# Program-order Vector engine over the two gated-merge loops, with the gate-row pipeline one step deeper and the low-half split deferred

A Trainium2 kernel in Tile, reviewed for correctness before it was run.

## The reference

~~~python
import jax, jax.numpy as jnp
from jax import lax
import numpy as np
D_MODEL = 2048
BATCH = 1
SEQ = 512
DEPTH = 1
D_A = D_MODEL // 2
HEAD_SIZE = 64
N_HEADS_A = D_A // HEAD_SIZE
LORA_W = 64
LORA_A = 64
D_B = D_MODEL // 2
CONV_GROUPS = 16
CONV_WIDTH = 3
N_BRANCH = 2
RMS_EPS = 1e-6
GN_EPS = 64e-5
COLS_A = 3 * D_A + LORA_W + LORA_A
OFF_ZA = COLS_A
OFF_B = OFF_ZA + D_A
OFF_GATE = OFF_B + 4 * D_B
N_IN = OFF_GATE + N_BRANCH * D_MODEL
kernel_name = "hybrid_rwkv7_shortconv_gated_merge"
def rms_norm(x, g):
    xf = x.astype(jnp.float32)
    y = xf * lax.rsqrt(jnp.mean(xf * xf, axis=-1, keepdims=True) + RMS_EPS)
    return (y * g.astype(jnp.float32)).astype(x.dtype)
def shift_time(u, n):
    return jnp.pad(u, ((0, 0), (n, 0), (0, 0)))[:, : u.shape[1]]
def wkv7_scan(r, decay, k, v, kk, b):
    def step(S, inp):
        r_t, w_t, k_t, v_t, kk_t, b_t = inp
        sa = jnp.einsum('bhvk,bhk->bhv', S, -kk_t)
        S = (S * w_t[:, :, None, :]
             + sa[..., None] * b_t[:, :, None, :]
             + v_t[..., None] * k_t[:, :, None, :])
        y_t = jnp.einsum('bhvk,bhk->bhv', S, r_t)
        return S, y_t
    xs = (jnp.swapaxes(r, 0, 1), jnp.swapaxes(decay, 0, 1), jnp.swapaxes(k, 0, 1),
          jnp.swapaxes(v, 0, 1), jnp.swapaxes(kk, 0, 1), jnp.swapaxes(b, 0, 1))
    bsz, _, nh, n = r.shape
    S0 = jnp.zeros((bsz, nh, n, n), jnp.float32)
    _, y = lax.scan(step, S0, xs)
    return jnp.swapaxes(y, 0, 1)
def rwkv7_mix(pa, w0, w2, a0, a2, k_k, k_a, r_k, lnx_g, lnx_b):
    bsz, t, _ = pa.shape
    pa = pa.astype(jnp.float32)
    r = pa[..., :D_A]
    k = pa[..., D_A:2 * D_A]
    v = pa[..., 2 * D_A:3 * D_A]
    xw = pa[..., 3 * D_A:3 * D_A + LORA_W]
    xa = pa[..., 3 * D_A + LORA_W:]
    f = lambda p: p.astype(jnp.float32)
    w_log = -jax.nn.softplus(-(f(w0) + jnp.tanh(xw) @ f(w2))) - 0.5
    decay = jnp.exp(-jnp.exp(w_log))
    a = jax.nn.sigmoid(f(a0) + xa @ f(a2))
    hs = (bsz, t, N_HEADS_A, HEAD_SIZE)
    kk = (k * f(k_k)).reshape(hs)
    kk = kk / jnp.maximum(jnp.sqrt(jnp.sum(kk * kk, axis=-1, keepdims=True)), 1e-12)
    k = k * (1.0 + (a - 1.0) * f(k_a))
    r_h, k_h, v_h = r.reshape(hs), k.reshape(hs), v.reshape(hs)
    b_h = kk * a.reshape(hs)
    y = wkv7_scan(r_h, decay.reshape(hs), k_h, v_h, kk, b_h)
    mu = jnp.mean(y, axis=-1, keepdims=True)
    var = jnp.mean(jnp.square(y - mu), axis=-1, keepdims=True)
    y = ((y - mu) * lax.rsqrt(var + GN_EPS)).reshape(bsz, t, D_A) * f(lnx_g) + f(lnx_b)
    bonus = jnp.sum(r_h * k_h * f(r_k), axis=-1, keepdims=True) * v_h
    return y + bonus.reshape(bsz, t, D_A)
def short_conv_mix(pb, conv_w):
    bg = pb[..., :D_B]
    cg = pb[..., D_B:2 * D_B]
    hb = pb[..., 2 * D_B:]
    u = cg * hb
    y = conv_w[0] * shift_time(u, 2) + conv_w[1] * shift_time(u, 1) + conv_w[2] * u
    return bg * y
def setup_inputs(seed: int = 0) -> dict:
    key = jax.random.key(seed)
    ks = jax.random.split(key, 24)
    L, D = DEPTH, D_MODEL
    nrm = lambda k, s, sc: jax.random.normal(k, s, jnp.float32) * sc
    return {
        "x": nrm(ks[0], (BATCH, SEQ, D), 1.0),
        "c": nrm(ks[1], (BATCH, D), 1.0),
        "ada_w": nrm(ks[2], (L, D, 3 * D), 0.5 * D ** -0.5),
        "ada_b": nrm(ks[3], (L, 3 * D), 0.01),
        "pre_gain": 1.0 + nrm(ks[4], (L, D), 0.05),
        "post_gain": 1.0 + nrm(ks[5], (L, D), 0.05),
        "w_in": nrm(ks[6], (L, D, N_IN), D ** -0.5),
        "mu_shift": jax.random.uniform(ks[7], (L, COLS_A), jnp.float32),
        "w0": nrm(ks[8], (L, D_A), 1.0),
        "w2": nrm(ks[9], (L, LORA_W, D_A), 0.5 * LORA_W ** -0.5),
        "a0": nrm(ks[10], (L, D_A), 0.5),
        "a2": nrm(ks[11], (L, LORA_A, D_A), 0.5 * LORA_A ** -0.5),
        "k_k": 0.85 + nrm(ks[12], (L, D_A), 0.05),
        "k_a": 1.0 + nrm(ks[13], (L, D_A), 0.05),
        "r_k": nrm(ks[14], (L, N_HEADS_A, HEAD_SIZE), 0.1),
        "lnx_gain": 1.0 + nrm(ks[15], (L, D_A), 0.05),
        "lnx_bias": nrm(ks[16], (L, D_A), 0.01),
        "conv_w": nrm(ks[17], (L, CONV_WIDTH, D_B), CONV_WIDTH ** -0.5),
        "p_a": nrm(ks[18], (L, D_A, D), D_A ** -0.5),
        "p_b": nrm(ks[19], (L, D_B, D), D_B ** -0.5),
        "w_out": nrm(ks[20], (L, D, D), D ** -0.5),
    }
def reference(x, c, ada_w, ada_b, pre_gain, post_gain, w_in, mu_shift, w0, w2, a0, a2,
              k_k, k_a, r_k, lnx_gain, lnx_bias, conv_w, p_a, p_b, w_out):
    D = D_MODEL
    c_act = jax.nn.silu(c)
    for l in range(DEPTH):
        mod = c_act @ ada_w[l] + ada_b[l]
        shift = mod[:, None, :D]
        scale = mod[:, None, D:2 * D]
        gate = mod[:, None, 2 * D:]
        h = rms_norm(x, pre_gain[l]) * (1.0 + scale) + shift
        proj = h @ w_in[l]
        pa = proj[..., :COLS_A]
        pa = pa + (shift_time(pa, 1) - pa) * mu_shift[l]
        z_a = proj[..., OFF_ZA:OFF_B]
        pb = proj[..., OFF_B:OFF_B + 3 * D_B]
        z_b = proj[..., OFF_B + 3 * D_B:OFF_GATE]
        g_a = proj[..., OFF_GATE:OFF_GATE + D]
        g_b = proj[..., OFF_GATE + D:]
        y_a = rwkv7_mix(pa, w0[l], w2[l], a0[l], a2[l], k_k[l], k_a[l], r_k[l],
                        lnx_gain[l], lnx_bias[l]).astype(x.dtype)
        y_a = (y_a * jax.nn.silu(z_a)) @ p_a[l]
        y_b = (short_conv_mix(pb, conv_w[l]) * jax.nn.silu(z_b)) @ p_b[l]
        m = jax.nn.sigmoid(g_a) * y_a + jax.nn.sigmoid(g_b) * y_b
        o = m @ w_out[l]
        x = x + gate * rms_norm(o, post_gain[l])
    return x
_drawn_inputs = setup_inputs
def setup_inputs(seed=0):
    import zlib
    import numpy as np
    out = dict(_drawn_inputs(seed))
    spreads = {}
    factors = {'ada_b': 4.421,
     'post_gain': 3.69,
     'w2': 3.985,
     'k_k': 36.959,
     'k_a': 4.656,
     'lnx_gain': 6.495,
     'lnx_bias': 51.062}
    for name, (base, spread) in spreads.items():
        noise = np.random.default_rng([zlib.crc32(name.encode()), seed]).standard_normal(out[name].shape)
        drawn = base * np.exp(spread * noise) if base else spread * noise
        out[name] = __import__('jax').numpy.asarray(drawn.astype(out[name].dtype))
    for name, factor in factors.items():
        out[name] = (out[name] * factor).astype(out[name].dtype)
    return out
~~~

## The kernel before

This version passed the check below.

Parts that the change does not touch are left out, as marked.

~~~python
import math
from contextlib import ExitStack
import concourse.bass as bass
import concourse.tile as tile
from concourse import mybir
from concourse._compat import with_exitstack
F32 = mybir.dt.float32
F32R = mybir.dt.float32r
I32 = mybir.dt.int32
AF = mybir.ActivationFunctionType
ALU = mybir.AluOpType
PSUM = bass.MemoryType.PSUM
DRAM = bass.MemoryType.DRAM
P = 128
T = 512
D = 2048
KT = D // P
DA = 1024
NP = DA // P
NH = 2
HS = 64
C = 64
NC = T // C
HB = C // 2
RMS_EPS = 1e-6
GN_EPS = 64e-5
NQ = D // T
NG4 = 4
DECAY = math.exp(-0.5)
MAGIC = 0x5F3759DF
WAIT = dict(w=9.41, a=1.49, k=5.88, kk=8.64, g0=9.5, g=2.2, inv=80.0, p=2.0, y=2.0, t=1.3, z=1.3, u=2.0,
            s=4.4, n=25.0, b=12.0, b2=6.0)
STEP = 0.66
URGENT = 3000
T_R, T_K, T_V, T_LORA, T_ZA, T_BG, T_CG, T_HB, T_ZB, T_GA, T_GB = 0, 8, 16, 24, 25, 33, 41, 49, 57, 65, 81
NT_IN = 97
PRM = {}
# ... lines 38 to 42 left out
NPRM = _n
NY = 3
NYC = 10
NM = 42
NGB, NGA = 16, 14
BANKS = dict(mm=2, pg=2, pc=2, py=1, sm=1)
NR = 4
NTMP = 7
RAW = 4
GROUPS = ((0, 1, 0, 4), (0, 2, 4, 16), (1, 1, 0, 4), (2, 2, 0, 16), (4, 2, 0, 12), (6, 2, 0, 12), (4, 4, 12, 16),
          (8, 4, 0, 12), (12, 4, 0, 12))
NX = 3
NFULL = 2
KREST = 8
NXY = 0
FIRST = (T_R, T_K, T_V, T_LORA) + tuple(t + i for i in range(NX) for t in (T_CG, T_HB, T_BG, T_ZB))
NADA = 6
NOPEN = 3
NSEQ = 2
COST = dict(c=2.36, m=1.1, h=1.0, hi=0.68, lo=1.35, dve=0.72, pool=1.35, rate=380e3, lag=2.2, begin=25.0, late=3.6,
            ahead=0.7)
ALL = {getattr(mybir.EngineType, e) for e in ("PE", "DVE", "Activation", "Pool", "SP")}
@with_exitstack
def trunk(ctx: ExitStack, tc: tile.TileContext, xT_d, x_d, prm_d, crow_d, ada1_d, ada2_d, rows_d, w_d, lora_d, pa_d, pb_d,
          wo_d, out_d):
    nc = tc.nc
    V, A, G, TE, S = nc.vector, nc.scalar, nc.gpsimd, nc.tensor, nc.sync
    cst = ctx.enter_context(tc.tile_pool(name="cst", bufs=1))
    hp = ctx.enter_context(tc.tile_pool(name="hp", bufs=1))
    wp = ctx.enter_context(tc.tile_pool(name="wp", bufs=1))
    ev = ctx.enter_context(tc.tile_pool(name="ev", bufs=1))
    yp = ctx.enter_context(tc.tile_pool(name="yp", bufs=NY))
    dp = ctx.enter_context(tc.tile_pool(name="dp", bufs=2, space=DRAM))
    psp = {"mm": ctx.enter_context(tc.tile_pool(name="psp", bufs=1, space=PSUM))}
    psp["pg"] = psp["mm"]
    def bank(tag, name, n=T):
        return psp[tag].tile([P, T], F32, tag=tag, bufs=BANKS[tag], name=name)[:, 0:n]
    def yslot(name, dt=F32, pool=yp):
        return pool.tile([P, T], dt, tag="ys", name=name)
    prm = cst.tile([P, NPRM], F32, name="prm")
# ... lines 83 to 86 left out
    ident = cst.tile([P, P], F32, name="ident")
    G.memset(ident, 1.0)
    G.affine_select(ident, ident, [[-1, P]], ALU.is_equal, 0.0, base=0, channel_multiplier=1)
    ones = cst.tile([P, C], F32, name="ones")
    G.memset(ones, 1.0)
    hsum = ev.tile([P, T], F32, tag="cv", bufs=1, name="hsum")[:, 0:P]
# ... lines 93 to 95 left out
    hsumr = cst.tile([P, P], F32R, name="hsumr")
    V.tensor_copy(hsumr, hsum)
    gmask = cst.tile([P, P], F32, name="gmask")
# ... lines 99 to 103 left out
    twoid = cst.tile([P, C], F32, name="twoid")
    V.tensor_copy(twoid[0:C, :], ident[0:C, 0:C])
    V.tensor_copy(twoid[C:P, :], ident[C:P, C:P])
    omu = cst.tile([P, 25], F32, name="omu")
    V.tensor_scalar(omu, pc("mu", 0, 25), -1.0, 1.0, ALU.mult, ALU.add)
    hw0 = cst.tile([P, 16], F32, name="hw0")
    V.tensor_scalar(hw0, pc("w0", 0, 16), 0.5, None, ALU.mult)
    oka = cst.tile([P, 8], F32, name="oka")
    V.tensor_scalar(oka, pc("ka", 0, 8), -1.0, 1.0, ALU.mult, ALU.add)
    def hslot(name, dt=F32R):
        return hp.tile([P, T], dt, tag="h", bufs=2 * KT, name=name)
    hH, hL = [None] * KT, [None] * KT
    def rsqrt(y, s, u, it=3):
        V.tensor_scalar(y.bitcast(I32), s.bitcast(I32), 1, None, ALU.logical_shift_right)
        V.tensor_scalar(y.bitcast(I32), y.bitcast(I32), -1, MAGIC, ALU.mult, ALU.add)
        for _ in range(it):
# ... lines 120 to 122 left out
    def split(H, L, src, eng=G):
        A.activation(H, src, AF.Copy)
        eng.tensor_tensor(L, src, H.bitcast(F32), ALU.subtract)
    def quarter(src, name):
        raw = wp.tile([P, 4, P], F32, tag="raw", bufs=RAW, name=f"raw_{name}")
        S.dma_start(raw, src)
        H = wp.tile([P, 4, P], F32R, tag="wH", bufs=4, name=f"wH_{name}")
        L = wp.tile([P, 4, P], F32R, tag="wL", bufs=4, name=f"wL_{name}")
# ... lines 131 to 136 left out
    def product(ps, src, rH, rL, name):
        n = len(rH)
        for q in range(n // 4):
            H, L = quarter(src(q), f"{name}_{q}")
# ... lines 141 to 143 left out
    def drive(stream, sides):
        now = 0.0
        with tc.manual_schedule(engines={mybir.EngineType.PE}):
            while stream or sides:
                for sd in list(sides):
                    while sd in sides and sd[1] <= now:
                        try:
                            with tc.high_priority(offset=sd[2]):
# ... lines 152 to 159 left out
                if stream:
                    try:
                        next(stream)
                    except StopIteration:
                        stream = None
                now += STEP
    def evac_z(ps, name):
        th = ev.tile([P, T], F32, tag="th", bufs=1, name=f"th_{name}")
        A.activation(th, ps, AF.Tanh, scale=0.5)
        o = yslot(name)
        V.scalar_tensor_tensor(o, th, 1.0, ps, ALU.add, ALU.mult)
        return o
    cs = cst.tile([P, KT], F32, name="cs")
    A.activation(cs, pc("c", 0, KT), AF.Tanh, scale=0.5)
    V.scalar_tensor_tensor(cs, cs, 1.0, pc("c", 0, KT), ALU.add, ALU.mult)
    V.tensor_scalar(cs, cs, 0.5, None, ALU.mult)
    first = {}
    mixers = ExitStack()
    gp = mixers.enter_context(tc.tile_pool(name="gp", bufs=4))
    for i in range(1 + NX):
        g4 = gp.tile([P, 4, T], F32, tag="Gm", name=f"firsts{i}")
        first.update({t: g4[:, k, :] for k, t in enumerate(FIRST[4 * i:4 * i + 4])})
    yb_s = dp.tile([NP, P, T], F32, tag="yb", bufs=1, name="yb_s")
    hold = {}
    def use_cg(i, ps):
        cg = ev.tile([P, T], F32, tag="cv", bufs=1, name=f"cg{i}")
        A.activation(cg, ps, AF.Copy)
        hold["cg", i] = cg
    def use_hb(i, ps):
        u = ev.tile([P, T], F32, tag="u", bufs=1, name=f"u{i}")
        V.tensor_tensor(u, ps, hold.pop(("cg", i)), ALU.mult)
        v = ev.tile([P, T], F32, tag="cv", bufs=1, name=f"cv{i}")
        A.activation(v, u, AF.Copy, scale=pc("cw", 16 + i))
        V.scalar_tensor_tensor(v[:, 1:T], u[:, 0:T - 1], pc("cw", 8 + i), v[:, 1:T], ALU.mult, ALU.add)
        V.scalar_tensor_tensor(v[:, 2:T], u[:, 0:T - 2], pc("cw", i), v[:, 2:T], ALU.mult, ALU.add)
# ... lines 195 to 197 left out
    def use_zb(i, ps):
        yb = evac_z(ps, f"yb{i}")
        V.scalar_tensor_tensor(yb, hold.pop(("cv", i)), 0.5, yb, ALU.mult, ALU.mult)
        S.dma_start(yb_s[i], yb)
    USES = ((T_CG, use_cg), (T_HB, use_hb), (T_BG, use_bg), (T_ZB, use_zb))
    with tc.tile_pool(name="ap", bufs=1) as ap, tc.tile_pool(name="psa", bufs=1, space=PSUM) as psa:
        order = tc.manual_schedule(engines=ALL)
        order.__enter__()
        xT = [hslot(f"x{k}", F32) for k in range(KT)]
        crow = ap.tile([P, D], F32, tag="ada", bufs=NADA, name="crow")[0:1, :]
        A.dma_start(crow, crow_d)
        ada, accs = {}, {}
        def fetch(j, parts=(0, 1)):
            for i in parts:
                ada[j, i] = ap.tile([P, D], F32, tag="ada", bufs=NADA, name=f"ada{j}_{i}")
# ... lines 213 to 220 left out
        def load():
            k0, n, ts = blocks[len(raws)]
            raw = wp.tile([P, 4, P], F32, tag="raw", bufs=RAW, name=f"fraw{k0}_{ts[0]}")
# ... lines 224 to 228 left out
        def halve():
            k0, n, ts = blocks[len(loaded)]
            raw, at = raws[len(loaded)]
            H = wp.tile([P, 4, P], F32R, tag="wH", bufs=4, name=f"fH{k0}_{ts[0]}")
            L = wp.tile([P, 4, P], F32R, tag="wL", bufs=4, name=f"fL{k0}_{ts[0]}")
# ... lines 234 to 238 left out
        orow = ap.tile([P, P], F32, name="orow")[0:1, :]
        G.memset(orow, 1.0)
        ab1 = ap.tile([P, KT], F32, name="ab1")
        V.tensor_scalar(ab1, pc("ab", KT, KT), 1.0, None, ALU.add)
        V.tensor_tensor(ab1, ab1, pc("pre", 0, KT), ALU.mult)
        cth = ap.tile([P, D], F32, tag="ada", bufs=NADA, name="cth")[0:1, :]
        A.activation(cth, crow, AF.Tanh, scale=0.5)
        V.scalar_tensor_tensor(crow, cth, 1.0, crow, ALU.add, ALU.mult)
        csr = psa.tile([P, D], F32, name="csr")
        def columns(j, i):
            if i == 0:
                accs[j] = ap.tile([P, 2], F32, tag="acc", bufs=3, name=f"acc{j}")
            V.scalar_tensor_tensor(ada[j, i], ada[j, i], 0.5, csr, ALU.mult, ALU.mult, accum_out=accs[j][:, i:i + 1])
        xs, md = {}, {}
        def scales(j):
            md[j] = ap.tile([P, 2], F32, tag="md", bufs=3, name=f"md{j}")
            A.activation(md[j][:, 1:2], accs[j][:, 1:2], AF.Identity, bias=ab1[:, j:j + 1], scale=pc("pre", j))
            A.activation(md[j][:, 0:1], accs[j][:, 0:1], AF.Identity, bias=pc("ab", j))
        def modulate(j, rstd):
            xs[j] = ap.tile([P, T], F32, tag="t", bufs=3, name=f"xs{j}")
# ... lines 259 to 261 left out
        def lower(j):
            V.scalar_tensor_tensor(hL[j], xs.pop(j), md[j][:, 0:1], hH[j].bitcast(F32), ALU.add, ALU.subtract)
        pss = bank("mm", "pss")
        for k in range(KT):
            sq = ap.tile([P, T], F32, tag="t", bufs=3, name=f"sq{k}")
# ... lines 267 to 272 left out
        sums = ap.tile([P, T], F32, tag="t", bufs=3, name="sums")
        A.activation(sums, pss, AF.Copy)
        pst = bank("pg", "pst", 4)
        for i in range(4):
            TE.matmul(pst[:, i:i + 1], sums[:, i * P:(i + 1) * P], ones[:, 0:1], start=True, stop=True)
        columns(0, 0)
        ms = ap.tile([P, 3, 4], F32, name="ms")
        V.tensor_scalar(ms[:, 0], pst, 1.0 / (32 * D), RMS_EPS, ALU.mult, ALU.add)
        rsqrt(ms[:, 1], ms[:, 0], ms[:, 2])
        rsb = ap.tile([P, 4, P], F32, tag="t", bufs=3, name="rsb")
        V.tensor_copy(rsb, ms[:, 1].unsqueeze(2).to_broadcast([P, 4, P]))
        psr = bank("mm", "psr")
        for i in range(4):
            TE.matmul(psr[:, i * P:(i + 1) * P], rsb[:, i, :], ident, start=True, stop=True)
# ... lines 287 to 291 left out
        rstd = ap.tile([P, T], F32, name="rstd")
# ... lines 293 to 318 left out
        def pump():
            while True:
                b = len(loaded)
                if b < len(blocks) and b - 4 < done and come.get(b, 1e9) <= now:
                    halve()
                    clk["act"] = max(clk["act"], now) + COST["hi"]
                    clk["pool"] = max(clk["act"], clk["pool"]) + COST["lo"]
                    cut[b] = clk["pool"]
                elif len(raws) < len(blocks) and len(raws) < len(loaded) + RAW:
                    load()
                    come[len(raws) - 1] = land(4 * P * P * 4)
                elif prep and begins(prep[0]) <= now + COST["ahead"]:
                    w, j = prep.pop(0)
                    clk["dve"] = max(begins((w, j)), now - 0.3) + COST[w[0]]
                    if w == "m":
# ... lines 334 to 350 left out
        def evict(t, k0, ps):
            if k0 == 0:
                A.activation(first[t], ps, AF.Copy)
                clk["act"] = max(clk["act"], now) + COST["hi"]
                return
# ... lines 356 to 359 left out
            else:
                c = ap.tile([P, T], F32, tag="s", bufs=3, name=f"fs{k0}_{t}")
                A.activation(c, ps, AF.Copy)
                G.tensor_tensor(first[t], first[t], c, ALU.add)
                clk["act"] = max(clk["act"], now) + COST["hi"]
                clk["pool"] = p
        count = 0
        while units or opened:
            pump()
            u = next((u for u in opened if ready.get(u[3] + u[5], 1e9) <= now and u[3] + u[5] not in
                      [e[1] for e in prep if e[0] == "h"]), None)
            if u is None and units and len(opened) < NOPEN:
                b, t, k0, n = units[0]
                if cut.get(b, 1e9) <= now and k0 not in [e[1] for e in prep] and ready[k0] <= now:
                    units.pop(0)
                    u = [b, t, bank(("mm", "pg")[count % 2], f"fps{k0}_{t}"), k0, n, 0]
                    opened.append(u)
                    count += 1
            if u is None:
                now += 0.1
                continue
# ... lines 381 to 385 left out
            if u[5] == n:
                opened.remove(u)
                evict(t, k0, ps)
                left[b] -= 1
                while done < len(blocks) and left[done] == 0:
                    done += 1
        order.__exit__(None, None, None)
    psp["pc"] = psp["py"] = psp["sm"] = ctx.enter_context(tc.tile_pool(name="psq", bufs=1, space=PSUM))
    early = [("b", j, T_GB + j) for j in range(NGB)] + [("a", j, T_GA + j) for j in range(KT - NGA, KT)]
    gate_s = {e[:2]: k for k, e in enumerate(early)}
    th_s = dp.tile([len(early), P, T], F32, tag="th", bufs=1, name="th_s")
    ya_s = dp.tile([NP, P, T], F32, tag="ya", bufs=1, name="ya_s")
    with tc.tile_pool(name="rp", bufs=1) as rp:
        def tmp(name, dt=F32):
            return rp.tile([P, T], dt, tag="t", bufs=NTMP, name=name)
# ... lines 401 to 405 left out
        def lerp(dst, ps, i):
            m = ev.tile([P, T], F32, tag="th", bufs=1, name=f"lm{i}")
            A.activation(m, ps, AF.Copy, scale=pc("mu", i))
            V.scalar_tensor_tensor(dst[:, 1:T], ps[:, 1:T], omu[:, i:i + 1], m[:, 0:T - 1], ALU.mult, ALU.add)
            V.tensor_scalar(dst[:, 0:1], ps[:, 0:1], omu[:, i:i + 1], None, ALU.mult)
        keep = rp.tile([P, NC // 4, C], F32, name="keep")
        G.memset(keep, 1.0)
# ... lines 413 to 419 left out
        laH = [rp.tile([P, T], F32R, name=f"laH{i}") for i in range(2)]
        laL = rp.tile([P, T], F32R, name="laL")
        wz = rp.tile([P, 2, P], F32R, name="wz")
        halves = (slice(0, HS), slice(HS, P))
        for i, b in enumerate(halves):
            A.activation(laH[i][b, :], la[b, :], AF.Copy)
            G.tensor_tensor(laL[b, :], la[b, :], laH[i][b, :].bitcast(F32), ALU.subtract)
            A.activation(wz[halves[1 - i], i], ident[halves[1 - i], :], AF.Copy, scale=0.0)
            A.activation(laH[i][halves[1 - i], :], twin[halves[1 - i], :], AF.Copy)
        def lowrank(ps, w, i):
            TE.matmul(ps, w, laH[i], start=True, stop=False)
# ... lines 431 to 433 left out
        def prepare(j, got, out):
            n = f"_{j}"
            wa = rp.tile([P, 2, P], F32R, tag="wa", name="wa" + n)
            raw = tmp("raw" + n).rearrange("p (a b c) -> p a b c", a=2, b=2)
            S.dma_start(raw[:, 0], lora_d[j])
            for i, b in enumerate(halves):
                o = halves[1 - i]
                A.activation(wa[b, i], raw[b, 0, i], AF.Copy)
                A.activation(wz[b, i], raw[b, 0, i], AF.Copy)
                A.activation(raw[o, 1, i].bitcast(F32R), raw[o, 0, i], AF.Copy)
                G.tensor_tensor(wa[o, i], raw[o, 0, i], raw[o, 1, i], ALU.subtract)
            yield 0, WAIT["w"]
            psw = small("w" + n)
            lowrank(psw, wa[:, 0], 0)
            lw = tmp("lw" + n)
            A.activation(lw, psw, AF.Tanh, bias=hw0[:, j:j + 1], scale=0.5)
            V.tensor_scalar(lw, lw, -0.5 * DECAY, -0.5 * DECAY, ALU.mult, ALU.add)
            cum3 = c3(lw)
# ... lines 452 to 454 left out
            dec = rp.tile([P, NC, C + 1], F32, tag="dec", name="dec" + n)
            G.memset(dec[:, :, 0:1], 1.0)
            A.activation(dec[:, :, 1:C + 1], cum3, AF.Exp)
            A.activation(lw, lw, AF.Exp, scale=-1.0)
            end = rp.tile([P, NC], F32, tag="end", bufs=2, name="end" + n)
            A.activation(end.unsqueeze(2), dec[:, :, C:C + 1], AF.Copy)
            yield 0.5, WAIT["a"]
            psa = small("a" + n)
            lowrank(psa, wa[:, 1], 1)
            a = tmp("a" + n)
            A.activation(a, psa, AF.Tanh, bias=hw0[:, 8 + j:9 + j], scale=0.5)
            V.tensor_scalar(a, a, 0.5, 0.5, ALU.mult, ALU.add)
            while "k" not in got:
                yield 0, 0
            kr = got["k"]
            sq = tmp("sq" + n)
            A.activation(sq, kr, AF.Square, scale=pc("kk", j))
            sH, sL = tmp("sH" + n, F32R), tmp("sL" + n, F32R)
            split(sH, sL, sq)
            yield 0.5, WAIT["k"]
            psk = small("k" + n)
            within(psk, hsumr, sH, sL)
            V.tensor_scalar(sq, psk, 1e-24, None, ALU.max)
            kk = tmp("kk" + n)
            rsqrt(kk, sq, tmp("ku" + n))
# ... lines 480 to 487 left out
            AR = rp.tile([P, NC, P], F32, tag="AR", bufs=2, name="AR" + n)
            BK = blocks_of(j)
# ... lines 490 to 505 left out
            bon = rp.tile([P, T], F32, tag="bon", bufs=2, name="bon" + n)
# ... lines 507 to 509 left out
        BKs = [rp.tile([P, NC, 2, P], F32, name="BK0"), gp.tile([P, NC, 2, P], F32, tag="Gm", name="BK1")]
        GG = rp.tile([P, 2, NC, P], F32, name="GG0")
        XB = rp.tile([P, NC, P], F32, name="XB")
        SB = rp.tile([P, 2, P], F32, name="SB")
        UB = rp.tile([P, P], F32, name="UB")
# ... lines 515 to 517 left out
        def room_of(name, zero=False):
            if name not in rooms:
                rooms[name] = gp.tile([P, 2, NC, P], F32, tag="Gm", name=name)
# ... lines 521 to 527 left out
        def invert(j, AR, out, **_):
            n = f"_{j}"
            yield 0, WAIT["g0"]
            GB, GK = room_of("GG") if j % 2 else (GG[:, 0], GG[:, 1])
            BK = BKs[j % 2]
# ... lines 533 to 539 left out
            NB = NH * NC * 2
            s1 = dp.tile([NH * NC, 2, HB, HB], F32, tag="s1", name="s1" + n)
# ... lines 542 to 545 left out
            M = rp.tile([P, NC * P], F32, tag="M", name="M" + n)
            wide = lambda r: M[r:r + NB].rearrange("p (a b) -> p a b", a=HB)
            part = lambda i, h: M[blk[h][1], i * NC * HB:(i + 1) * NC * HB].rearrange("p (c t) -> p c t", c=NC)
            X, XT = wide(0), wide(C)
            TT = M.rearrange("p (a b) -> p a b", a=HB)
            for g in range(NG4):
                S.dma_start(TT[g * NB:(g + 1) * NB], s1.rearrange("q b s t -> (q b) s t"))
            Xg = rp.tile([P, HB, HB // NG4], F32, tag="Xg", name="Xg" + n)
# ... lines 554 to 556 left out
            for s in range(HB - 1):
                m, u = HB - 1 - s, s // NG4 + 1
                w = rp.tile([P, 76], F32, tag="invt", name=f"invt{n}_{s}")[:, 0:m * u].rearrange(
# ... lines 560 to 567 left out
            s2 = dp.tile([NH * NC, 2, HB, HB], F32, tag="s2", name="s2" + n)
            S.dma_start(s2.rearrange("q b t j -> (q b) t j"), X)
            s3 = dp.tile([NH * NC, 2, HB, HB], F32, tag="s3", name="s3" + n)
# ... lines 571 to 586 left out
            for h in range(NH):
                A.activation(part(0, h), ps[h][blk[h][1]], AF.Copy)
            yield 0.6, WAIT["p"]
            ps = lower("py", lambda h, c: part(1, h)[:, c, :], lambda h, c: part(0, h)[:, c, :])
            for h in range(NH):
                A.activation(XB[blk[h][1], :, blk[h][0]], ps[h][blk[h][1]], AF.Copy)
            out.update(GB=GB, GK=GK)
            yield 0.6, WAIT["y"]
        def four(tag, name):
            return bank(tag, name).rearrange("p (a b) -> p a b", a=4)
        def chunks(j, AR, GB, GK, bon, end, vpad, za, **_):
            n = f"_{j}"
            VB, YB = room_of("VY", True)
            Z, Kt = room_of("ZK")
            BK = BKs[j % 2]
            for c0 in (0, 4):
                cs4 = slice(c0, c0 + 4)
                for i in range(2):
# ... lines 605 to 607 left out
                    if i:
                        A.activation(Kt[:, cs4, :], pt, AF.Copy)
                    else:
                        for b in halves:
                            A.activation(GB[b, cs4, b], pt[b, :, b], AF.Copy)
                yield 0.9, WAIT["t"]
            for c0, m in ((0, 4), (4, 4), (8, 1)):
# ... lines 615 to 617 left out
                for h, b in enumerate(halves):
                    k0, k1 = max(c0 + h - 1, 0), min(c0 + m + h - 1, NC)
                    if k0 < k1:
                        w0 = k0 + 1 - h - c0
                        A.activation(VB[b, k0:k1, b], pv[b, w0:w0 + k1 - k0, b], AF.Copy)
                yield 0.12 * m, WAIT["t"]
            at["turned"] = j + 1
            turned.add(j)
            for c0 in (0, 4):
                pz = four("pg", f"pz{n}_{c0}")
                for k in range(4):
                    TE.matmul(pz[:, k, :], XB[:, c0 + k, :], GB[:, c0 + k, :], start=True, stop=True)
                A.activation(Z[:, c0:c0 + 4, :], pz, AF.Copy)
                yield 0.9, WAIT["z"]
            yt = tmp("yt" + n).rearrange("p (c v) -> p c v", c=NC)
            for c in range(NC):
# ... lines 634 to 640 left out
                for b in halves:
                    A.activation(UB[b, b], o1[b, b], AF.Copy)
                if c < NC - 1:
                    TE.matmul(o2, Kt[:, c, :], VB[:, c, :], start=True, stop=False)
# ... lines 645 to 648 left out
                if c < NC - 1:
                    for b in halves:
                        A.activation(S1[b, b], o2[b, b], AF.Copy, scale=end[b, c:c + 1])
                if c % 4 == 3:
                    for h in range(NH):
                        b, o = halves[h], halves[1 - h]
                        A.activation(yt[o, c - 3:c + 1, :], p1[o, :, b], AF.Copy)
                        V.tensor_tensor(yt[o, c - 3:c + 1, :], p2[o, :, b], yt[o, c - 3:c + 1, :], ALU.add)
                yield 0.22, WAIT["s"]
            at["chain"] = j + 1
            st = rp.tile([P, 4, NC], F32, tag="st", name="st" + n)
            m, s, rs, ru = (st[:, i, :] for i in range(4))
            V.tensor_reduce(m, yt, mybir.AxisListType.X, ALU.add)
            V.tensor_scalar(m, m, 1.0 / HS, None, ALU.mult)
            V.tensor_tensor(yt, yt, m.unsqueeze(2).to_broadcast([P, NC, C]), ALU.subtract)
            sq = tmp("ysq" + n).rearrange("p (c v) -> p c v", c=NC)
            A.activation(sq, yt, AF.Square)
            V.tensor_reduce(s, sq, mybir.AxisListType.X, ALU.add)
            V.tensor_scalar(s, s, 1.0 / HS, GN_EPS, ALU.mult, ALU.add)
            rsqrt(rs, s, ru)
# ... lines 669 to 675 left out
            y = tmp("y" + n)
            A.activation(y, yps, AF.Identity, bias=pc("lb", j), scale=pc("lg", j))
            G.tensor_tensor(y, y, bon, ALU.add)
            yield 1.8, 0.0
# ... lines 680 to 685 left out
        def col(t, name, use, k0=0):
            ps = bank("mm", f"ps_{name}")
            for q in range(k0 // 4, KT // 4):
                H, L = quarter(w_d[t, q], f"{name}_{q}")
# ... lines 690 to 698 left out
        def use_rkv(j, t, ps):
            if t // NP == 2:
                pad = rp.tile([P, T + 2 * C], F32, tag="v", bufs=2, name=f"v{t}")
                d = pad[:, C:C + T]
            else:
                d = rp.tile([P, T], F32, tag="rk", bufs=2, name=f"rk{t}")
# ... lines 705 to 710 left out
        def use_conv(i, t, f, ps):
# ... lines 712 to 714 left out
            f(i, ps)
            if i < NX and f is use_zb:
                at["extra"] += 1
        def use_za(j, ps):
            za[j] = evac_z(ps, f"za{j}")
        def use_gate(k, ps):
            th = yslot(f"th{k}")
            A.activation(th, ps, AF.Tanh, scale=0.5)
            S.dma_start(th_s[k], th)
        for t in (T_K, T_V, T_R):
            use_rkv(0, t, first[t])
# ... lines 726 to 729 left out
        convs = [(t + i, f, i) for i in range(NFULL, NP) for t, f in USES]
        gates = list(range(NP))
        waiting = list(early)
        turned, begun = set(), {0}
        at = {"ops": 0, "inv": 0, "chunks": 0, "extra": 0, "turned": 0, "chain": 0}
        def room(j):
            return at["ops"] >= j and (j < NR - 2 or j - (NR - 2) in turned)
        def main():
            while triples or convs or gates or waiting:
                if triples and at["extra"] == NX - NFULL and (triples[0][1] != T_K or room(triples[0][0])):
                    j, t = triples.pop(0)
                    begun.add(j)
                    yield from col(t + j, f"c{t + j}", lambda ps: use_rkv(j, t + j, ps))
                elif gates and gates[0] <= at["chunks"] + (0 if convs else 1):
                    j = gates.pop(0)
                    yield from col(T_ZA + j, f"c{T_ZA + j}", lambda ps: use_za(j, ps))
                elif convs:
                    t, f, i = convs.pop(0)
                    yield from col(t, f"c{t}", lambda ps: use_conv(i, t, f, ps), KREST if i < NX else 0)
                elif waiting:
                    b, j, t = waiting.pop(0)
                    yield from col(t, f"c{t}", lambda ps: use_gate(gate_s[b, j], ps))
                else:
# ... lines 753 to 759 left out
        drive(main(), [
            [side("chunks", lambda j: at["inv"] > j and "bon" in ops[j], lambda j: chunks(j, za=za, **ops[j])),
             0.0, URGENT],
            [side("inv", lambda j: at["ops"] > j,
# ... lines 764 to 766 left out
    with tc.tile_pool(name="mp", bufs=1) as mp, tc.tile_pool(name="yc", bufs=NYC) as yc:
        def mslot(name, dt=F32):
            return mp.tile([P, T], dt, tag="ms", bufs=NM, name=name)
        def tanh_gate(j, tg, name, slot):
            ps1 = bank("mm", f"pg_{name}{j}")
            product(ps1, lambda q: w_d[tg + j, q], hH, hL, f"g{name}{j}")
            th = slot(f"th_{name}{j}")
            A.activation(th, ps1, AF.Tanh, scale=0.5)
            return th
        def gated(j, tg, p_d, yH, yL, name):
            if (name, j) in held:
                th = held.pop((name, j))
            elif (name, j) in gate_s:
                th = ev.tile([P, T], F32, tag=("th", "cv")[j % 2], bufs=1, name=f"th_{name}{j}")
                S.dma_start(th, th_s[gate_s[name, j]])
            else:
                th = tanh_gate(j, tg, name, lambda nm: ev.tile([P, T], F32, tag="th", bufs=1, name=nm))
            ps2 = bank("pg", f"py_{name}{j}")
            product(ps2, lambda q: p_d[j, q], yH, yL, f"p{name}{j}")
            return th, ps2
        held = {("a", 0): tanh_gate(0, T_GA, "a", mslot)}
        bHL = [(mslot(f"bH{i}", F32R), mslot(f"bL{i}", F32R)) for i in range(NP)]
        for i in range(NP):
            yb = yslot(f"yb{i}", pool=yc)
            S.dma_start(yb, yb_s[i])
            split(*bHL[i], yb, V)
        bH, bL = zip(*bHL)
        gg = [mslot(f"gg{n}") for n in range(NQ)]
        onesr = mp.tile([P, P], F32R, name="onesr")
        for i in range(2):
            V.tensor_copy(onesr[:, i * C:(i + 1) * C], ones)
        rows, gates, gsum = {}, {}, {}
        def gate_load(e):
            rows[e] = mslot(f"gr{e}")
            S.dma_start(rows[e], ada2_d[e % KT, :, e // KT * T:(e // KT + 1) * T])
        def gate_add(e):
            n, kk = e // KT, e % KT
            if kk:
                V.scalar_tensor_tensor(gsum[n], rows.pop(e), cs[:, kk:kk + 1], gsum[n], ALU.mult, ALU.add)
            else:
                gsum[n] = bank(("pc", "pc", "py", "mm")[n], f"gsum{n}")
                V.tensor_scalar(gsum[n], rows.pop(e), cs[:, 0:1], None, ALU.mult)
        def gate_split(n):
            gates[n] = mslot(f"gH{n}", F32R), mslot(f"gL{n}", F32R), mslot(f"row{n}_0"), mslot(f"row{n}_1")
            for i in range(2):
                S.dma_start(gates[n][2 + i], rows_d[i:i + 1, n * T:(n + 1) * T].to_broadcast([P, T]))
            split(gates[n][0], gates[n][1], gsum.pop(n), V)
        def gate_row(n):
            pg = bank("sm" if n < NQ - 1 else "pg", f"pgate{n}")
            gH, gL, r0, r1 = gates.pop(n)
            TE.matmul(pg, onesr, gH, start=True, stop=False)
            TE.matmul(pg, onesr, gL, start=False, stop=True)
            V.tensor_tensor(gg[n], pg, r0, ALU.add)
            V.tensor_tensor(gg[n], gg[n], r1, ALU.mult)
        def gate_step(i):
            for e in (2 * i - 2, 2 * i - 1):
                if 0 <= e < NQ * KT:
                    gate_add(e)
            for e in (2 * i, 2 * i + 1):
                if e < NQ * KT:
                    gate_load(e)
            if i % 8 == 2 and i > 8:
                gate_split(i // 8 - 1)
            if i % 8 == 4 and i > 8:
                gate_row(i // 8 - 1)
        mr = [None] * KT
        for j in range(KT):
            th, ps2 = gated(j, T_GB, pb_d, bH, bL, "b")
            mr[j] = mslot(f"m{j}")
            V.scalar_tensor_tensor(mr[j], th, 1.0, ps2, ALU.add, ALU.mult)
            gate_step(j)
        aH, aL = [], []
        for i in range(NP):
            if i < NP - 1:
                ya = ev.tile([P, T], F32, tag=("cv", "u")[i % 2], bufs=1, name=f"ya{i}")
                S.dma_start(ya, ya_s[i])
            else:
                ya = za[i]
            H = yslot(f"aH{i}", F32R, yc)
            L = yslot(f"aL{i}", F32R) if i < NY - 1 else mslot(f"aL{i}", F32R)
            split(H, L, ya, V)
            aH.append(H)
            aL.append(L)
        mH, mL = [None] * KT, [None] * KT
        for i, j in enumerate((1, 0) + tuple(range(2, KT))):
            th, ps2 = gated(j, T_GA, pa_d, aH, aL, "a")
            V.scalar_tensor_tensor(th, th, 1.0, ps2, ALU.add, ALU.mult)
            m = ev.tile([P, T], F32, tag="u", bufs=1, name=f"mm{j}")
            G.tensor_tensor(m, th, mr[j], ALU.add)
            H, L = mslot(f"mH{j}", F32R), mslot(f"mL{j}", F32R)
            A.activation(H, m, AF.Copy, scale=0.5)
            V.scalar_tensor_tensor(L, m, 0.5, H.bitcast(F32), ALU.mult, ALU.subtract)
            mH[j], mL[j] = H, L
            gate_step(KT + i)
        o = [[None] * NQ for _ in range(4)]
        ssq = cst.tile([P, 4, NQ], F32, name="ssq")
        def wo(n, k, last):
            raw = mslot(f"wo{n}_{k}") if last else wp.tile([P, T], F32, tag="raw", bufs=RAW, name=f"wo{n}_{k}")
            S.dma_start(raw, wo_d[k, :, n * T:(n + 1) * T])
            if last:
                H, L = hslot(f"oH{k}"), hslot(f"oL{k}")
            else:
                H = wp.tile([P, T], F32R, tag="wH", bufs=4, name=f"oH{n}_{k}")
                L = wp.tile([P, T], F32R, tag="wL", bufs=4, name=f"oL{n}_{k}")
            split(H, L, raw, V if last else G)
            return H, L
        def osum(i, n, ps):
            sq = ev.tile([P, T], F32, tag="th", bufs=1, name=f"osq{i}_{n}")
            A.activation(sq, ps, AF.Square, accum_out=ssq[:, i, n:n + 1])
        def omm(ps, i, k, W):
            m0 = slice(i * P, (i + 1) * P)
            three(ps, mH[k][:, m0], mL[k][:, m0], W[0], W[1], k == 0, k == KT - 1)
        for n in range(NQ - 1):
            tags = ("pc", "pc", "py", "sm") if n % 2 == 0 else ("mm", "mm", "pg", "pg")
            pso = [bank(tags[i], f"po{n}_{i}") for i in range(4)]
            for k in range(KT):
                W = wo(n, k, False)
                for i in range(4):
                    omm(pso[i], i, k, W)
                if n == 0 and k < 5:
                    gate_step(2 * KT + k)
            for i in range(4):
                o[i][n] = yslot(f"o{i}_{n}", pool=yc if n < 2 else yp)
                osum(i, n, pso[i])
                V.tensor_tensor(o[i][n], pso[i], gg[n], ALU.mult)
        Ws = [wo(NQ - 1, k, True) for k in range(KT)]
        for i in range(4):
            rs = cst.tile([P, 4], F32, tag="rs", bufs=2, name=f"ors{i}")
            V.tensor_reduce(rs[:, 0:1], ssq[:, i, 0:NQ - 1], mybir.AxisListType.X, ALU.add)
            V.tensor_scalar(rs[:, 0:1], rs[:, 0:1], D * RMS_EPS, None, ALU.add)
            xr = [mslot(f"xr{i}_{n}") for n in range(NQ)]
            for n in range(NQ):
                S.dma_start(xr[n], x_d[i * P:(i + 1) * P, n * T:(n + 1) * T])
            ps = bank(("mm", "pg")[i % 2], f"pl{i}")
            for k in range(KT):
                omm(ps, i, k, Ws[k])
            osum(i, NQ - 1, ps)
            og = ev.tile([P, T], F32, tag=("u", "cv")[i % 2], bufs=1, name=f"ol{i}")
            V.tensor_tensor(og, ps, gg[NQ - 1], ALU.mult)
            V.tensor_scalar(rs[:, 1:2], ssq[:, i, NQ - 1:NQ], rs[:, 0:1], 1.0 / D, ALU.add, ALU.mult)
            rsqrt(rs[:, 2:3], rs[:, 1:2], rs[:, 3:4])
            A.activation(o[i][0], o[i][0], AF.Copy, scale=rs[:, 2:3])
            G.tensor_tensor(xr[0], o[i][0], xr[0], ALU.add)
            o[i][NQ - 1] = og
            for n in (1, 2, 3, 0):
                if n:
                    V.scalar_tensor_tensor(xr[n], o[i][n], rs[:, 2:3], xr[n], ALU.mult, ALU.add)
                S.dma_start(out_d[i * P:(i + 1) * P, n * T:(n + 1) * T], xr[n])
_INS = ["xT", "x", "prm", "crow", "ada1", "ada2", "rows", "w", "lora", "pa", "pb", "wo"]
def _lay(x, c, ada_w, ada_b, pre_gain, post_gain, w_in, mu_shift, w0, w2, a0, a2, k_k, k_a, r_k, lnx_gain, lnx_bias,
         conv_w, p_a, p_b, w_out):
    import numpy as np
    def cols(v):
        return np.asarray(v).reshape(-1, P).T
    def quarters(w):
        w = np.asarray(w)
        k, n = w.shape
        return w.reshape(k // T, 4, P, n // P, P).transpose(3, 0, 2, 1, 4)
    ada = np.asarray(ada_w)[0]
    ab = np.asarray(ada_b)[0]
    return {
# ... lines 928 to 936 left out
        "lora": np.stack([np.tile(np.asarray(v)[0], (2, 1)).reshape(P, NP, P) for v in (w2, a2)], axis=2).transpose(
# ... lines 938 to 942 left out
def kernel(**inputs):
    import numpy as _np
    import concourse.bacc as _bacc
    import concourse.tile as _tile
    from concourse import mybir as _mybir
    from concourse.bass_utils import run_bass_kernel_spmd as _run
    laid = _lay(**inputs)
    nc = _bacc.Bacc("TRN2", target_bir_lowering=False, num_devices=1)
    arrays, args = {}, []
    for name in _INS:
        a = _np.ascontiguousarray(laid[name])
        arrays[f"in_{name}_dram"] = a
        args.append(nc.dram_tensor(f"in_{name}_dram", a.shape, _mybir.dt.from_np(a.dtype), kind="ExternalInput").ap())
    args.append(nc.dram_tensor("out_0_dram", (T, D), _mybir.dt.float32, kind="ExternalOutput").ap())
# ... lines 957 to 961 left out
~~~

## The change

The change pins the Vector engine to program order while the two gated projections are merged, so that work which frees PSUM banks is not displaced by filler work. To keep an in-order engine from stalling, operands are requested earlier. Gate rows are loaded two steps ahead of their accumulation instead of one, the gate split and gate row move one step later, and the low half of each merged tile is computed one iteration late, after the next tile's first Vector operation. One extra gate step is added in the first output-projection pass to drain the longer pipeline.

~~~diff
--- before.py
+++ after.py
@@ -818,18 +818,20 @@
             TE.matmul(pg, onesr, gL, start=False, stop=True)
             V.tensor_tensor(gg[n], pg, r0, ALU.add)
             V.tensor_tensor(gg[n], gg[n], r1, ALU.mult)
         def gate_step(i):
-            for e in (2 * i - 2, 2 * i - 1):
-                if 0 <= e < NQ * KT:
-                    gate_add(e)
             for e in (2 * i, 2 * i + 1):
                 if e < NQ * KT:
                     gate_load(e)
-            if i % 8 == 2 and i > 8:
+            if i % 8 == 5 and i > 8:
+                gate_row(i // 8 - 1)
+            for e in (2 * i - 4, 2 * i - 3):
+                if 0 <= e < NQ * KT:
+                    gate_add(e)
+            if i % 8 == 3 and i > 8:
                 gate_split(i // 8 - 1)
-            if i % 8 == 4 and i > 8:
-                gate_row(i // 8 - 1)
+        inline = tc.manual_schedule(engines={mybir.EngineType.DVE})
+        inline.__enter__()
         mr = [None] * KT
         for j in range(KT):
             th, ps2 = gated(j, T_GB, pb_d, bH, bL, "b")
             mr[j] = mslot(f"m{j}")
@@ -846,19 +848,23 @@
             L = yslot(f"aL{i}", F32R) if i < NY - 1 else mslot(f"aL{i}", F32R)
             split(H, L, ya, V)
             aH.append(H)
             aL.append(L)
-        mH, mL = [None] * KT, [None] * KT
+        mH, mL, mm = [None] * KT, [None] * KT, {}
+        def low(j):
+            V.scalar_tensor_tensor(mL[j], mm.pop(j), 0.5, mH[j].bitcast(F32), ALU.mult, ALU.subtract)
         for i, j in enumerate((1, 0) + tuple(range(2, KT))):
             th, ps2 = gated(j, T_GA, pa_d, aH, aL, "a")
             V.scalar_tensor_tensor(th, th, 1.0, ps2, ALU.add, ALU.mult)
-            m = ev.tile([P, T], F32, tag="u", bufs=1, name=f"mm{j}")
-            G.tensor_tensor(m, th, mr[j], ALU.add)
-            H, L = mslot(f"mH{j}", F32R), mslot(f"mL{j}", F32R)
-            A.activation(H, m, AF.Copy, scale=0.5)
-            V.scalar_tensor_tensor(L, m, 0.5, H.bitcast(F32), ALU.mult, ALU.subtract)
-            mH[j], mL[j] = H, L
+            for b in list(mm):
+                low(b)
+            mm[j] = ev.tile([P, T], F32, tag="u", bufs=1, name=f"mm{j}")
+            G.tensor_tensor(mm[j], th, mr[j], ALU.add)
+            mH[j], mL[j] = mslot(f"mH{j}", F32R), mslot(f"mL{j}", F32R)
+            A.activation(mH[j], mm[j], AF.Copy, scale=0.5)
             gate_step(KT + i)
+        low(j)
+        inline.__exit__(None, None, None)
         o = [[None] * NQ for _ in range(4)]
         ssq = cst.tile([P, 4, NQ], F32, name="ssq")
         def wo(n, k, last):
             raw = mslot(f"wo{n}_{k}") if last else wp.tile([P, T], F32, tag="raw", bufs=RAW, name=f"wo{n}_{k}")
@@ -882,9 +888,9 @@
             for k in range(KT):
                 W = wo(n, k, False)
                 for i in range(4):
                     omm(pso[i], i, k, W)
-                if n == 0 and k < 5:
+                if n == 0 and k < 6:
                     gate_step(2 * KT + k)
             for i in range(4):
                 o[i][n] = yslot(f"o{i}_{n}", pool=yc if n < 2 else yp)
                 osum(i, n, pso[i])
~~~

## The check

The check is the build for the chip, then a run in the instruction-level simulator with its race detector on. The run must end, and the outputs must be finite and agree with the reference within bounds. The ways it can end:

A. it passes
B. a data race: two accesses to the same memory (SBUF, PSUM or DRAM) that nothing orders, a PSUM bank conflict among them
C. a semaphore race: a wait that different increments can meet, or an increment or clear that is not ordered with a wait and can change what the wait sees
D. deadlock or hang: instructions wait on each other for ever, whether the build finds the cycle, the simulator stops, or the run times out
E. NaN or inf turns up in an output or on the way
F. wrong values: finite, but they differ from the reference by more than the check allows
G. a read of memory that was never written or still holds another tile's data, or an access out of bounds
H. the build refuses the kernel: no space, an operand or instruction that the hardware rules do not allow, or a check of the builder such as low-precision accumulation
I. the chip stops the program with an error

## The review, before the run

**Gate pipeline indices.** Step `i` loads rows 2i and 2i+1 and adds rows 2i-4 and 2i-3.
- Group n gets its last add at step 8n+9, is split at 8n+11 and has its row built at 8n+13.
- The last load is at step 31, the last add at 33, the last split at 35 and the last row at 37.
- `k < 6` supplies steps 32 to 37, so every row is popped once and each `gg[n]` exists before use. Safe.

**Deferred low half.** `low(b)` precedes the first write of the next `mm[j]` on the single-slot "u" tag. The trailing `low(j)` handles j=15. Indices and arithmetic match the old code. Safe.

**PSUM.** `gsum` uses pc, pc, py, mm, and each bank is released by its split.
- "sm" serves rows 0 to 2, then `pso[3]`.
- Row 3 takes "pg" before pass n=1 asks for it.
- Only j=1 of the second loop still uses "mm" for a gate.
- Banks fit, and Tile orders the accesses.

**Races, NaN, bounds.** Tile still generates all semaphores, no shape or dtype changes, and every tile is written before it is read. Safe.

**Slots of tag "ms", `NM = 42`.** This place deserves the least trust. The lookahead holds four rows between steps instead of two, and Vector can no longer step past an instruction that lacks a slot.

First loop, tightest point (step 13):
- `held` 1, `bHL` 16, `mr` 14, rows 22..27 6, `gates[0]` 4: total 41.
- `gg[0]` makes 42. It fits exactly.

Second loop, after iteration i=10 (step 26):
- `gg` 2, `mr` 5, `mH` 11, `mL` 10, `aL2..aL7` 6, rows 50..53 4: total 38.

Iteration i=11 (j=11, step 27), in code order:
- `low(10)` writes `mL[10]`: 39.
- The Pool add releases `mr[11]`: 38. `mH[11]` makes 39.
- Loads 54 and 55: 41.
- Adds 50 and 51 release two: 39.
- `gate_split(2)`: the two DMAs into `row2_0` and `row2_1`: 41.
- `A.activation(H, src, AF.Copy)` into `gH2`: 42.
- `eng.tensor_tensor(L, src, ...)` on Vector needs a slot for `gL2`: the 43rd.

What could free a slot while Vector is held at that instruction:
- `mr[12]` to `mr[15]` are freed by `G.tensor_tensor(mm[j], th, mr[j])`. That needs iteration 12's `V.scalar_tensor_tensor(th, ...)`, which is later on Vector.
- Rows 52..55 are freed by `gate_add`, later on Vector.
- `row2_0` and `row2_1` are freed by `gate_row(2)`, which needs `gL2`.
- `gH2` is also read by the blocked subtraction itself.
- `aL2..aL7` are freed after the j=15 product. PE can run only two "pg" banks ahead before it needs Vector to drain one.
- `mH`, `mL` and `gg` live into the output projection.

Nothing outside the blocked queue can release a slot, so the wait is circular. The loads of 54 and 55 cannot be pushed behind `gL2`, because first writes of one tag keep code order.

The old version was tight here too. At old step 28, after `H` took the last slot, `L` found all 42 in use. Vector was free to run `gate_add(54)` and `gate_add(55)` first, which released two. The line `inline = tc.manual_schedule(engines={mybir.EngineType.DVE})` removes that escape, while two more rows stay resident and `NM` is unchanged. The later `low` returns only one slot.

The remaining doubt is whether manual scheduling truly blocks behind an instruction that lacks a slot. Its use for PE and for all engines elsewhere, with a hand-modelled clock, suggests that it does. The scheduler would find this deadlock at build.

Chances: A 0.13, B 0.01, C 0.01, D 0.80, E 0.005, F 0.015, G 0.01, H 0.015, I 0.005.

Forecast: D.

## The result

The version deadlocked.

~~~text
DeadlockException: Deadlock detected!
Tile th_a14_13394 (needed by I-13395, InstDMACopy from kernel.py::781) is waiting for a slot of tag 'th' of pool 'ev' (bufs=1); all of that tag's slots are held by th_a12_13285.
Tile gL2_13278 (needed by I-13284, InstTensorTensor from kernel.py::125) is waiting for a slot of tag 'ms' of pool 'mp' (bufs=42); all of that tag's slots are held by aL2_12537, aL3_12543, aL4_12549, aL5_12555, aL6_12561, aL7_12565, gH2_13277, gg0_11750, gg1_11751, gr52_13218, gr53_13220, gr54_13271, gr55_13273, m12_12368, m13_12415, m14_12467, m15_12514, mH0_12733, mH10_13215, mH11_13268, mH1_12683, mH2_12785, mH3_12838, mH4_12898, mH5_12950, mH6_13007, mH7_13059, mH8_13111, mH9_13163, mL0_12734, mL10_13216, mL1_12684, mL2_12786, mL3_12839, mL4_12899, mL5_12951, mL6_13008, mL7_13060, mL8_1311 [cut]
Tile th_a15_13446 (needed by I-13447, InstDMACopy from kernel.py::781) is waiting for a slot of tag 'cv' of pool 'ev' (bufs=1); all of that tag's slots are held by th_a13_13337.
Tile py_a14_13396 (needed by I-13403, InstMatmult from kernel.py::134) is waiting for a slot of tag 'pg' of pool 'psp' (bufs=2); all of that tag's slots are held by py_a12_13287, py_a13_13339.
Tile oH0_0_13507 (needed by I-13509, InstActivation from kernel.py::124) is waiting for a slot of tag 'wH' of pool 'wp' (bufs=4); all of that tag's slots are held by wH_pa14_0_13399, wH_pa14_1_13417, wH_pa15_0_13451, wH_pa15_1_13469.
Tile wo0_4_13589 (needed by I-13590, InstDMACopy from kernel.py::871) is waiting for a slot of tag 'raw' of pool 'wp' (bufs=4); all of that tag's slots are held by wo0_0_13505, wo0_1_13525, wo0_2_13545, wo0_3_13563.
If the tiles on a line above must be live at the same time, raise bufs= for their tag or give some of them another tag.
  line 963, in kernel: with _tile.TileContext(nc) as tc:
~~~

## The repair

A later version passed the same check. Against the failing version:

~~~diff
--- before.py
+++ after.py
@@ -785,56 +785,64 @@
             product(ps2, lambda q: p_d[j, q], yH, yL, f"p{name}{j}")
             return th, ps2
         held = {("a", 0): tanh_gate(0, T_GA, "a", mslot)}
         bHL = [(mslot(f"bH{i}", F32R), mslot(f"bL{i}", F32R)) for i in range(NP)]
         for i in range(NP):
             yb = yslot(f"yb{i}", pool=yc)
             S.dma_start(yb, yb_s[i])
             split(*bHL[i], yb, V)
         bH, bL = zip(*bHL)
-        gg = [mslot(f"gg{n}") for n in range(NQ)]
+        gg = [None] * NQ
         onesr = mp.tile([P, P], F32R, name="onesr")
         for i in range(2):
             V.tensor_copy(onesr[:, i * C:(i + 1) * C], ones)
         rows, gates, gsum = {}, {}, {}
         def gate_load(e):
             rows[e] = mslot(f"gr{e}")
             S.dma_start(rows[e], ada2_d[e % KT, :, e // KT * T:(e // KT + 1) * T])
         def gate_add(e):
             n, kk = e // KT, e % KT
             if kk:
                 V.scalar_tensor_tensor(gsum[n], rows.pop(e), cs[:, kk:kk + 1], gsum[n], ALU.mult, ALU.add)
             else:
-                gsum[n] = bank(("pc", "pc", "py", "mm")[n], f"gsum{n}")
+                gsum[n] = mslot("gsum") if n == NQ - 1 else bank(("pc", "pc", "mm")[n], f"gsum{n}")
                 V.tensor_scalar(gsum[n], rows.pop(e), cs[:, 0:1], None, ALU.mult)
         def gate_split(n):
-            gates[n] = mslot(f"gH{n}", F32R), mslot(f"gL{n}", F32R), mslot(f"row{n}_0"), mslot(f"row{n}_1")
+            gates[n] = mslot(f"gH{n}", F32R), mslot(f"gL{n}", F32R)
+            row = gsum.pop(n)
+            V.tensor_copy(gates[n][0], row)
+            V.tensor_tensor(gates[n][1], row, gates[n][0].bitcast(F32), ALU.subtract)
+        def gate_row(n):
+            rr = [yslot(f"row{n}_{i}", pool=yc) for i in range(2)]
             for i in range(2):
-                S.dma_start(gates[n][2 + i], rows_d[i:i + 1, n * T:(n + 1) * T].to_broadcast([P, T]))
-            split(gates[n][0], gates[n][1], gsum.pop(n), V)
-        def gate_row(n):
-            pg = bank("sm" if n < NQ - 1 else "pg", f"pgate{n}")
-            gH, gL, r0, r1 = gates.pop(n)
+                S.dma_start(rr[i], rows_d[i:i + 1, n * T:(n + 1) * T].to_broadcast([P, T]))
+            pg = bank("pg" if n == 2 else "sm", f"pgate{n}")
+            gH, gL = gates.pop(n)
             TE.matmul(pg, onesr, gH, start=True, stop=False)
             TE.matmul(pg, onesr, gL, start=False, stop=True)
-            V.tensor_tensor(gg[n], pg, r0, ALU.add)
-            V.tensor_tensor(gg[n], gg[n], r1, ALU.mult)
+            gg[n] = mslot(f"gg{n}")
+            V.tensor_tensor(gg[n], pg, rr[0], ALU.add)
+            V.tensor_tensor(gg[n], gg[n], rr[1], ALU.mult)
+        def at_place(i):
+            return (2 * i, 2 * i + 1) if i < KT else (KT + i,)
         def gate_step(i):
-            for e in (2 * i, 2 * i + 1):
+            if i - 2 in ENDS:
+                gate_row(ENDS.index(i - 2))
+            if i >= 2:
+                for e in at_place(i - 2):
+                    if e < NQ * KT:
+                        gate_add(e)
+            for e in at_place(i):
                 if e < NQ * KT:
                     gate_load(e)
-            if i % 8 == 5 and i > 8:
-                gate_row(i // 8 - 1)
-            for e in (2 * i - 4, 2 * i - 3):
-                if 0 <= e < NQ * KT:
-                    gate_add(e)
-            if i % 8 == 3 and i > 8:
-                gate_split(i // 8 - 1)
+            if i in ENDS:
+                gate_split(ENDS.index(i))
+        ENDS = [max(i for i in range(3 * KT) if (n + 1) * KT - 1 in at_place(i)) + 3 for n in range(NQ)]
         inline = tc.manual_schedule(engines={mybir.EngineType.DVE})
         inline.__enter__()
         mr = [None] * KT
         for j in range(KT):
             th, ps2 = gated(j, T_GB, pb_d, bH, bL, "b")
             mr[j] = mslot(f"m{j}")
             V.scalar_tensor_tensor(mr[j], th, 1.0, ps2, ALU.add, ALU.mult)
             gate_step(j)
         aH, aL = [], []
@@ -883,20 +891,20 @@
             m0 = slice(i * P, (i + 1) * P)
             three(ps, mH[k][:, m0], mL[k][:, m0], W[0], W[1], k == 0, k == KT - 1)
         for n in range(NQ - 1):
             tags = ("pc", "pc", "py", "sm") if n % 2 == 0 else ("mm", "mm", "pg", "pg")
             pso = [bank(tags[i], f"po{n}_{i}") for i in range(4)]
             for k in range(KT):
                 W = wo(n, k, False)
                 for i in range(4):
                     omm(pso[i], i, k, W)
-                if n == 0 and k < 6:
-                    gate_step(2 * KT + k)
+                if 2 * KT + KT * n + k <= ENDS[-1] + 2:
+                    gate_step(2 * KT + KT * n + k)
             for i in range(4):
                 o[i][n] = yslot(f"o{i}_{n}", pool=yc if n < 2 else yp)
                 osum(i, n, pso[i])
                 V.tensor_tensor(o[i][n], pso[i], gg[n], ALU.mult)
         Ws = [wo(NQ - 1, k, True) for k in range(KT)]
         for i in range(4):
             rs = cst.tile([P, 4], F32, tag="rs", bufs=2, name=f"ors{i}")
             V.tensor_reduce(rs[:, 0:1], ssq[:, i, 0:NQ - 1], mybir.AxisListType.X, ALU.add)
             V.tensor_scalar(rs[:, 0:1], rs[:, 0:1], D * RMS_EPS, None, ALU.add)
~~~

## Which parts matter

Each of these was run through the same check:

- only the part of the repair at lines 807 to 831 (from `gsum[n] = bank(("pc", "pc", "py", "mm")[n], f"gsum{n}")`) of the failing version: was refused by the build ("  line 971, in kernel: with _tile.TileContext(nc) as tc:")
- the repair without its part at lines 794 to 794 (from `gg = [mslot(f"gg{n}") for n in range(NQ)]`) of the failing version: passed the check

## Why

**The waiter.** The second line of the message names the root. `gL2` needs a slot of tag 'ms' (`NM = 42`), and the instruction that needs it is `eng.tensor_tensor(L, src, H.bitcast(F32), ALU.subtract)` inside `split`, with `eng` being Vector. The new test `if i % 8 == 3 and i > 8:` fires at steps 11, 19, 27 and 35. `gate_split(2)` is therefore in `gate_step(27)`, which is trip i=11, j=11 of the second loop.

**The slots at that point, in code order.**
- `aL2`..`aL7`: 6
- `gg0`, `gg1`: 2
- `m12`..`m15`: 4
- `mH0`..`mH11`: 12
- `mL0`..`mL10`: 11
- rows 52..55: 4, since step 27 loads 54 and 55 and adds 50 and 51
- `row2_0`, `row2_1`: 2
- `gH2`: 1

That makes 42, so `gL2` is the 43rd. The printed holders agree; the list is cut after `mL8`, and the count supplies `mL9` and the two row tiles.

**Why no slot comes free.** Every holder is first written before `gL2`, and every release lies behind it.
- `m12` is read by the Pool add of trip 12. That add needs trip 12's Vector operation on `th`, which follows the blocked subtraction in code.
- Rows 52 and 53 are consumed by step 28's `gate_add`, rows 54 and 55 by step 29's. Both are on Vector.
- `row2_0`, `row2_1` and `gH2` wait for `gate_row(2)` at step 29, which reads `gL2`.
- The `aL` tiles need the j=15 product. `mH`, `mL` and `gg` live into the output projection.

`inline = tc.manual_schedule(engines={mybir.EngineType.DVE})` keeps Vector in code order, so it cannot run ahead to a release.

**The other lines are downstream.** `py_a14` waits for 'pg' banks held by `py_a12` and `py_a13`, which Vector has not drained. `th_a14` and `th_a15` wait behind `th_a12` and `th_a13`. The 'wH' and 'raw' lines follow from the stalled j=14 and j=15 products.

**What the change added.** It carries four rows between steps instead of two, which the deferred `low` offsets by one slot only. It also removed Vector's freedom. By count in code order, the earlier version also reached 42 in the trip of its step 28, and it passed; Vector could there run `gate_add(54)` and `gate_add(55)` before the blocked `L`.

**What the repair does.** The part at lines 807 to 831 changes the demand.
- `at_place` loads one row per step from step 16, so two rows are held between steps from step 17 to the end of the second loop.
- `ENDS` becomes 10, 18, 34, 50, so the third split leaves the second loop, and with it the Vector pin.
- The `row` tiles move to pool `yc` and are fetched in `gate_row`.

By count, step 27 then holds 37, and the second loop peaks at 40 in trip i=14. The j=15 product has released the six `aL` tiles before `low(14)` and the final `low(j)` write. The in-order region stays, so this is a cure and not a way round the checker.

The moved `gsum` and `pgate` banks fit the later schedule; they do not cause the drop in 'ms' demand at step 27.

**What the runs decide.** The repair without line 794 passed, so `gg = [None] * NQ` is not needed. A slot is taken at the first write, not at the call.

The 807–831 part alone was refused, and only the `with` line of the message is shown. Without the longer drain condition, the steps stop at 37. Rows past 53 are never loaded, and `gate_row(3)`, due at step 52, never runs, so `gg[3]` is never written. That is a likely reason, not one the text confirms. The drain condition belongs with the new schedule.

**Not settled.** No run separates the slower row rate, the later split and the move of the row tiles. Removing only the pin was not run. `NM = 43` was not run; by count of slots alone, 43 slots would run out next at `mL11`. `low(11)` would need a 44th slot, and `m12` frees only after `mm12` takes the single "u" slot that `low(11)` must release.

## On a chip

Nothing reaches a chip, because the cycle over slots is found while `TileContext` builds the schedule and no program comes out. This rests on the tool message, a `DeadlockException` raised at `with _tile.TileContext(nc) as tc:`.

## The review in hindsight

The forecast was right and named the exact tile. The deciding step was the count in code order through trip i=11, ending with "needs a slot for `gL2`: the 43rd". The tool's holder list matches it entry by entry: six `aL`, two `gg`, rows 52 to 55, `m12` to `m15`, `mH0` to `mH11`, and the `mL` tiles as far as they are printed.

What turned a full tag into a deadlock was the next step. For each holder the review asked which instruction releases it and whether that instruction stands behind the blocked one on Vector. The remark that PE can run only two "pg" banks ahead also appears in the message, as `py_a12` and `py_a13` holding both.

The one doubt it left open was whether manual scheduling really blocks behind an instruction without a slot. The build's deadlock bears that out. The comparison with old step 28 also holds by count: 42 after `H`, with the releasing `gate_add` calls later in code.

## What to carry to other kernels

When an engine is pinned to code order, recount every shared tag at each trip. A schedule that fitted only because the engine could run a later release first may now deadlock. For the first write that finds the tag full, place every holder's releasing instruction in code order and see whether it, or an instruction it needs, stands behind the waiter on the pinned engine. A deeper load lookahead costs slots in the same tag, so check its peak where it meets temporary tiles such as a split. If the lookahead schedule changes, extend the loop that drains it.
